# A change to a kernel

A Trainium2 kernel in raw Bass. Each change is traced through the code before it is run; then its result is given, and at the end why.

## The inputs

From the reference program:

~~~python
D_MODEL = 1024
BATCH = 1
SEQ = 512
DEPTH = 1
CHUNK = 64
Q_BLOCK = 128
MEM_LEN = 256
SB_HEADS = 8
SB_HEAD_DIM = 64
SB_W = SB_HEADS * SB_HEAD_DIM
RET_HEADS = 8
RET_QK_DIM = 64
RET_V_DIM = 128
RET_QK_W = RET_HEADS * RET_QK_DIM
RET_V_W = RET_HEADS * RET_V_DIM
ROPE_BASE = 10000.0
IN_SPLITS = (SB_W, SB_W, SB_W, RET_QK_W, RET_QK_W, RET_V_W, RET_V_W, D_MODEL, D_MODEL)
IN_W = sum(IN_SPLITS)
X_HEADS = 4
X_HEAD_DIM = D_MODEL // X_HEADS
N_EXPERTS = 32
TOP_K = 4
D_FF = D_MODEL
SWIGLU_LIMIT = 7.0
SWIGLU_ALPHA = 1.702
EXPERT_BLOCK = 128
NORM_EPS = 1e-5
kernel_name = "hybrid_stickbreak_retention_xattn_moe"
_drawn_inputs = setup_inputs
def setup_inputs(seed: int = 0) -> dict:
    key = jax.random.key(seed)
    ks = jax.random.split(key, 20)
    f32 = jnp.float32
    def w(k, shape, fan_in):
        return jax.random.normal(k, shape, f32) * fan_in ** -0.5
    def gain(k, shape):
        return 1.0 + 0.02 * jax.random.normal(k, shape, f32)
    L = DEPTH
    return {
        "x": jax.random.normal(ks[0], (BATCH, SEQ, D_MODEL), f32),
        "mem": jax.random.normal(ks[1], (BATCH, MEM_LEN, D_MODEL), f32),
        "g_mix": gain(ks[2], (L, D_MODEL)),
        "w_in": w(ks[3], (L, D_MODEL, IN_W), D_MODEL),
        "w_sb_o": w(ks[4], (L, SB_W, D_MODEL), SB_W),
        "w_ret_o": w(ks[5], (L, RET_V_W, D_MODEL), RET_V_W),
        "w_mix_out": w(ks[6], (L, D_MODEL, D_MODEL), D_MODEL),
        "g_xattn": gain(ks[7], (L, D_MODEL)),
        "g_mem": gain(ks[8], (L, D_MODEL)),
        "w_cq": w(ks[9], (L, D_MODEL, D_MODEL), D_MODEL),
        "w_ckv": w(ks[10], (L, D_MODEL, 2 * D_MODEL), D_MODEL),
        "w_co": w(ks[11], (L, D_MODEL, D_MODEL), D_MODEL),
        "g_moe": gain(ks[12], (L, D_MODEL)),
        "w_router": w(ks[13], (L, D_MODEL, N_EXPERTS), D_MODEL),
        "b_router": 0.01 * jax.random.normal(ks[14], (L, N_EXPERTS), f32),
        "w_exp_in": w(ks[15], (L, N_EXPERTS, D_MODEL, 2 * D_FF), D_MODEL),
        "b_exp_in": 0.01 * jax.random.normal(ks[16], (L, N_EXPERTS, 2 * D_FF), f32),
        "w_exp_out": w(ks[17], (L, N_EXPERTS, D_FF, D_MODEL), D_FF),
        "b_exp_out": 0.01 * jax.random.normal(ks[18], (L, N_EXPERTS, D_MODEL), f32),
        "g_final": gain(ks[19], (D_MODEL,)),
    }
def setup_inputs(seed=0):
    import zlib
    import numpy as np
    out = dict(_drawn_inputs(seed))
    spreads = {}
    factors = {'g_xattn': 3.022,
     'g_mem': 4.384,
     'b_exp_in': 37.054,
     'b_exp_out': 42.805,
     'g_final': 8.027,
     'g_moe': 5.034,
     'b_router': 7.202}
    for name, (base, spread) in spreads.items():
        noise = np.random.default_rng([zlib.crc32(name.encode()), seed]).standard_normal(out[name].shape)
        drawn = base * np.exp(spread * noise) if base else spread * noise
        out[name] = __import__('jax').numpy.asarray(drawn.astype(out[name].dtype))
    for name, factor in factors.items():
        out[name] = (out[name] * factor).astype(out[name].dtype)
    return out
~~~

## The kernel

This version passes the check below. Parts that the changes do not touch are left out, as marked.

~~~python
import itertools
from contextlib import ExitStack
import numpy as np
import concourse.bass as bass
from concourse import mybir
ALU = mybir.AluOpType
ACT = mybir.ActivationFunctionType
F32 = mybir.dt.float32
F32R = mybir.dt.float32r
BF16 = mybir.dt.bfloat16
U32 = mybir.dt.uint32
AX = mybir.AxisListType
P = 128
T = 512
TT = T // P
D = 1024
# ... lines 17 to 22 left out
NE = 32
TOPK = 4
# ... lines 25 to 29 left out
GR = 3
CAP = 32 * GR
SMALL = 10
BIG = NE - SMALL
CYCLE = (3, 3, 2)
CYCLES = (NE - 2) // 3
LOW = 64
LAST_ROW = (BIG - 1) * CAP + (SMALL - 1) * LOW
LATE_ROW = LAST_ROW + LOW
# ... lines 39 to 52 left out
EC = W1 + W2
# ... lines 54 to 86 left out
        self.name, self.kind, self.chunks, self.tiles, self.cols, self.owner = spec
# ... lines 88 to 136 left out
def layer_kernel(nc, x, mem, g_mix, w_in, w_sb_o, w_ret_o, w_mix_out, g_xattn, g_mem, w_cq, w_ckv, w_co,
                 g_moe, w_router, b_router, w_exp_in, b_exp_in, w_exp_out, b_exp_out, g_final,
                 c_mats, c_rot, c_dec, c_tok, out):
    slabs, DENSE, outs_total = lay_slabs()
    assert DENSE % RAW == 0
    DP = 2 * DENSE
# ... lines 143 to 149 stand in the diff
            return ctx.enter_context(nc.sbuf_tensor(name, shape, dt))
        def sem(name):
            return ctx.enter_context(nc.semaphore(name))
        dense = ExitStack()
        def early(name, shape, dt=F32):
            return dense.enter_context(nc.sbuf_tensor(name, shape, dt))
        ident = sb("ident", [P, P])[:, :]
        small = sb("small", [P, 100])
        work = sb("work", [P, 15360])
        ps = ctx.enter_context(nc.psum_tensor("ps", [P, 8, 512], F32))
# ... lines 160 to 169 left out
        ring = sb("ring", [P, EC, CH])
        moe = sb("moe", [P, 8192 + 3 * D])
        bias_f = moe[:, 8192:8192 + 3 * D]
        bias_b = sb("bias_b", [P, 2 * D + D], BF16)
# ... lines 174 to 184 left out
        def w_(a, n):
            return work[:, a:a + n]
# ... lines 187 to 195 left out
        cosine, sine = w_(0, T), w_(T, T)
# ... lines 197 to 200 left out
        res = view(8192, TT, D)
        xs2 = view(0, TT, D)
        q_x, k_x, v_x = view(0, KT, T), view(4096, KT, M), view(6144, MT, D)
        mem_nat = view(12288, MT, D)
# ... lines 205 to 213 left out
        h_nat = view(0, TT, D)
        h_t = view(4096, 4, T)
        g_moe_b = w_(7168, D)
        mats2 = view(12288, 4, P)
        before, ones, iota, exp_rows = (mats2[:, n, :] for n in range(4))
        fill = {3: mats2[:, 0, 0:CAP], 2: mats2[:, 1, 0:LOW]}
        logit = view(12800, TT, NE)
        before_b, ones_b = (w_(15104 + 64 * n, 64).bitcast(BF16) for n in range(2))
        sel_b = w_(15232, 64).bitcast(BF16).rearrange("p (t e) -> p t e", t=TT)
        g_moe_c = small[:, 0:8]
        logit_t = work[:, 6656:7168]
        square = w_(0, 4096).rearrange("p (t n) -> p t n", t=8)
        ss_more = xmax
        at = 12928
        names = {}
        for name, n in (("top", 32), ("topi", 32), ("idxf", 16), ("gate", 16), ("gsum", 4), ("grec", 4), ("nmax", 4),
                        ("rk", 16), ("jj", 16), ("rowf", 16), ("rowi", 16), ("oh", 512), ("sel", 128),
# ... lines 231 to 237 stand in the diff
        w_rt = view(6144, KT, NE)
        top = names["top"].rearrange("p (t n) -> p t n", t=TT)
        topi = names["topi"].bitcast(U32).rearrange("p (t n) -> p t n", t=TT)
        idxf = names["idxf"].rearrange("p (t n) -> p t n", t=TT)
        gate = names["gate"].rearrange("p (t n) -> p t n", t=TT)
        rowi, rowj = names["rowi"].bitcast(U32), names["rowj"].bitcast(U32)
        oh = names["oh"].rearrange("p (t k e) -> p t k e", t=TT, k=TOPK)
        oh2 = moe[:, 1792:2304].rearrange("p (t k e) -> p t k e", t=TT, k=TOPK)
        sel = names["sel"].rearrange("p (t e) -> p t e", t=TT)
        rank = names["rank"].rearrange("p (t e) -> p t e", t=TT)
# ... lines 248 to 254 stand in the diff
        holder = moe[0:1, 2816:2816 + NE * NE].rearrange("p (e f) -> p e f", e=NE)
        place = moe[:, 3840:3840 + NE]
        place_n = moe[:, 3872:3872 + NE]
        order_f = moe[0:1, 3904:3904 + NE]
        OB = (BLK - 1) * NE
        ov_ex, ov_pos, ov_c = (names["oh"][0:1, OB * n:OB * n + OB] for n in range(3))
        ov_tab = names["oh"][0:1, 3 * OB:3 * OB + OVER]
        def m_(a, n):
            return moe[:, a:a + n]
        xrows = moe[0:CAP, 0:D]
        def x_t(g):
            return m_(1024, KT * 32 * g).rearrange("p (k n) -> p k n", k=KT)
        def act_t(g):
            return m_(3328, g * 256).rearrange("p (h j s n) -> p h j s n", h=2, j=g, s=4)
        glu_s = m_(1792, GR * 256).rearrange("p (j a n) -> p j a n", j=GR, a=2)
        act_n = m_(2560, GR * 256).rearrange("p (j a n) -> p j a n", j=GR, a=2)
        y_sb = m_(4096, GR * 256).rearrange("p (j n) -> p j n", j=GR)
        pick = m_(4864, TT * CAP // 2).bitcast(BF16).rearrange("p (t n) -> p t n", t=TT)
        pick_f = m_(4096, TT * CAP).rearrange("p (t n) -> p t n", t=TT)
        tok_b = m_(5056, TT).bitcast(BF16).rearrange("p (t c) -> p t c", t=TT)
        idx = moe[0:CAP, 5060:5061].bitcast(U32)
        sel_now, sel_old, sel_last = (sel_c[0:96, n, :] for n in range(3))
        def held(s):
            if s < FIRST:
                return ring[:, s, :] if s < EC else m_(5120 + CH * (s - EC), CH)
            return w_((4096, 6144, 2048)[s - FIRST], CH)
        pick_l = w_(1536, T).rearrange("p (t h n) -> p t h n", t=TT, h=2)
# ... lines 282 to 290 stand in the diff
        o_sb = view(0, TT, D)
        op_h = oph[:, :].rearrange("p (t n) -> p t n", t=KT)
        op_l = opl[:, :].rearrange("p (t n) -> p t n", t=KT)
        op2_h = op2[:, 0:2048].rearrange("p (t n) -> p t n", t=4)
# ... lines 295 to 299 left out
        w_landed = [sem(f"w_landed{n}") for n in range(RAW)]
        w_ring = [sem(f"w_ring{n}") for n in range(FIRST)] + w_landed[0:SLOTS - FIRST]
        w_hi, w_lo, w_used = sem("w_hi"), sem("w_lo"), sem("w_used")
        in_x = [sem(f"in_x{t}") for t in range(TT)]
        in_mats, in_cols, in_rot, in_mem, in_res = (
            sem(n) for n in ("in_mats", "in_cols", "in_rot", "in_mem", "in_res"))
        in_dec = [sem("in_dec0"), sem("in_dec1")]
        in_gmix, in_neg = sem("in_gmix"), sem("in_neg")
        in_moe, in_bias, in_gfin = sem("in_moe"), sem("in_bias"), sem("in_gfin")
        act_chain, dve_chain = sem("act_chain"), sem("dve_chain")
        tile_done = sem("tile_done")
        tile_out = {"act": sem("tile_out_act"), "dve": sem("tile_out_dve")}
        tr_done, op_hi, op_lo = sem("tr_done"), sem("op_hi"), sem("op_lo")
        z_done, soft_raw, soft_done, zc_done, wexp_done, wts_done, o_done, o_hi, o_lo = (
            sem(n) for n in ("z_done", "soft_raw", "soft_done", "zc_done", "wexp_done", "wts_done", "o_done", "o_hi", "o_lo"))
        ln_done, neg_ready, soft_hi, soft_lo = (sem(n) for n in ("ln_done", "neg_ready", "soft_hi", "soft_lo"))
        rot_done, rot_out = sem("rot_done"), sem("rot_out")
        sc_done, sc_out, ro_done, ro_out = (sem(n) for n in ("sc_done", "sc_out", "ro_done", "ro_out"))
        rs_var, rs_sqrt, y_done = sem("rs_var"), sem("rs_sqrt"), sem("y_done")
        n_sq, n_inv, n_sqrt, n_xs = (sem(n) for n in ("n_sq", "n_inv", "n_sqrt", "n_xs"))
        xs_done, xs_max, xs_exp, xs_prob, xt_done, xt_out, xo_done = (
            sem(n) for n in ("xs_done", "xs_max", "xs_exp", "xs_prob", "xt_done", "xt_out", "xo_done"))
        ht_done, ht_out, lg_half, lgt_done, lgt_out, lg_done, gate_exp, rank_in, rank_done, route_done = (
            sem(n) for n in ("ht_done", "ht_out", "lg_half", "lgt_done", "lgt_out", "lg_done", "gate_exp", "rank_in",
                             "rank_done", "route_done"))
        in_rt, rt_ready, in_fill = sem("in_rt"), sem("rt_ready"), sem("in_fill")
        nat_ready, h_stored, b_one, b_hi, b_lo = (sem(n) for n in ("nat_ready", "h_stored", "b_one", "b_hi", "b_lo"))
        tok_ready, pick_ready, idx_done, idx_out, x_in = (
            sem(n) for n in ("tok_ready", "pick_ready", "idx_done", "idx_out", "x_in"))
        sel_ready, sel_used, xt_made, xt_kept, s_ready, lin_ready, act_ready = (
            sem(n) for n in ("sel_ready", "sel_used", "xt_made", "xt_kept", "s_ready", "lin_ready", "act_ready"))
        bias_turn, at_made, at_kept, y_third, y_kept, y_stored, order_ready = (
            sem(n) for n in ("bias_turn", "at_made", "at_kept", "y_third", "y_kept", "y_stored", "order_ready"))
# ... lines 333 to 342 stand in the diff
                if s.chunk0 <= g < s.chunk0 + s.chunks:
                    break
            half, name = g - s.chunk0, s.name
            order = list(slabs)
# ... lines 347 to 355 left out
        def expert_chunk(e, c):
            if c < W1:
                return w_exp_in[0, bass.ds(e, 1), c * P:(c + 1) * P, :].rearrange("o p n -> p (o n)")
            q = c - W1
            return w_exp_out[0, bass.ds(e, 1), 2 * P * q:2 * P * q + 2 * P, :].rearrange("o (p a) n -> p (o a n)", a=2)
        UP0 = DP + W1
        UPS, DOWNS = DP + W1 - W2, DP + W1 + EC
        LAST = DP + NE * EC
# ... lines 364 to 369 left out
            def wait(self):
                self.eng.wait_ge(self.s, self.n)
        def pair_out_act(act, p):
            act.wait_ge(o_done, 4 * p + 4)
            nc.scalar.activation(op2_h[:, p, :], ps[:, 6, :], ACT.Copy).then_inc(o_hi, 1)
        def cross_hi(act, hd):
            for dt in range(2):
                act.wait_ge(xo_done, 2 * hd + dt + 1)
                nc.scalar.activation(op_h[:, 2 * hd + dt, :], ps[:, 6 + dt, :], ACT.Copy).then_inc(op_hi, 1)
# ... lines 379 to 398 left out
        def _(sp):
# ... lines 400 to 430 left out
            def refill(e, c, k, turn=0):
                sp.wait_ge(w_used, turn + (DP + k - SLOTS + 1))
# ... lines 433 to 450 left out
            with sp.If(n > 0):
                sp.wait_ge(row_used, (TT - 1) * TOPK)
                with sp.Fori(0, OVER) as j:
                    with sp.If(j < n):
                        b = sp.value_load(table[0:1, bass.ds(j, 1)], min_val=0, max_val=OB - 1)
                        sp.wait_ge(w_used, j * EC + (DP + NE * EC))
# ... lines 457 to 464 left out
        def _(pool):
            pool.dma_start(ident, c_mats[0]).then_inc(in_mats, 16)
# ... lines 467 to 494 left out
            pool.dma_start(mats2, c_mats[4:8].rearrange("c p n -> p c n")).then_inc(in_moe, 16)
# ... lines 496 to 501 left out
            for r in range(3):
                rows = slice(32 * r, 32 * r + 32)
                pool.dma_start(bias_f[rows, 0:2 * D], b_exp_in[0]).then_inc(in_bias, 16)
                pool.dma_start(bias_f[rows, 2 * D:3 * D], b_exp_out[0]).then_inc(in_bias, 16)
            pool.wait_ge(in_bias, 96)
            nc.gpsimd.tensor_scalar(bias_f[0:96, D:2 * D], bias_f[0:96, D:2 * D], 1.0, None, ALU.add).then_inc(b_one, 1)
            pool.wait_ge(in_rt, 32)
            nc.gpsimd.tensor_tensor(w_rt, w_rt, g_moe_c.unsqueeze(2).to_broadcast([P, KT, NE]), ALU.mult).then_inc(rt_ready, 1)
# ... lines 510 to 513 left out
            pool.dma_start(mats2[:, 0:2, :], c_mats[8:10].rearrange("c p n -> p c n")).then_inc(in_fill, 16)
            def gather_rows(g):
                pool.indirect_dma_start(out=xrows[0:32 * g, :], out_offset=None, in_=h_rows,
                                        in_offset=bass.IndirectOffsetOnAxis(ap=idx[0:32 * g, :], axis=0),
                                        bounds_check=T - 1, oob_is_err=False).then_inc(x_in, 16)
            def expert_at(n):
                return pool.value_load(order[0:1, bass.ds(n, 1)], min_val=0, max_val=NE - 1)
            def bias_of(dst, e):
                nc.gpsimd.tensor_copy(dst, exp_rows[0:96, bass.ds(e, 1)].to_broadcast([96, 32])).then_inc(sel_ready, 1)
# ... lines 523 to 531 left out
            pool.wait_ge(idx_out, 1)
# ... lines 533 to 535 left out
            def step(p, old, e, g):
                pool.wait_ge(xt_made, p + 2)
                pool.wait_ge(idx_out, p + 2)
# ... lines 539 to 542 left out
            step(0, 0, 1, CYCLE[0])
            step(1, 1, expert_at(2), CYCLE[1])
            with pool.Fori(0, CYCLES - 1) as m:
                four = [expert_at(m * 3 + (2 + i)) for i in range(4)]
                for i in range(3):
                    step(m * 3 + (2 + i), four[i], four[i + 1], CYCLE[(i + 2) % 3])
            four = [expert_at(NE - 3 + i) for i in range(3)]
            step(NE - 3, four[0], four[1], CYCLE[2])
            pool.wait_ge(sel_used, NE - 1)
            bias_on(four[1], four[2])
            bias_of(sel_last, four[2])
            pool.wait_ge(w_used, DP + up_chunk(NE - 1, W1))
            pool.wait_ge(gl_made, 1)
            pool.wait_ge(y_stored, (NE - 2) * 64)
            def early_row(u):
# ... lines 558 to 576 stand in the diff
                pool.wait_ge(at_made, NE)
                nc.gpsimd.memset(xrows, 0.0).then_inc(zero_ready, 1)
                pool.wait_ge(zero_stored, 16)
                with pool.Fori(0, OVER) as j:
                    with pool.If(j < n):
                        b = pool.value_load(table[0:1, bass.ds(j, 1)], min_val=0, max_val=OB - 1)
                        pool.wait_ge(xt_made, j + NE)
                        pool.wait_ge(idx_out, j + NE)
                        pool.wait_ge(sel_used, j + (NE + 1))
# ... lines 586 to 592 stand in the diff
                        pool.wait_ge(over_used, u - ROWS + 1)
                    pool.indirect_dma_start(out=y_rows[u % ROWS], out_offset=None, in_=y_over,
                                            in_offset=bass.IndirectOffsetOnAxis(ap=rowj[:, u:u + 1], axis=0)
                                            ).then_inc(row_in[u % ROWS], 16)
# ... lines 597 to 603 stand in the diff
            def split(g):
                slot = g % SPL
                c = g // 2
                if g % 2 == 0:
                    act.wait_ge(w_landed[c % RAW], 16 * (c // RAW + 1))
                if g >= SPL:
                    act.wait_ge(w_used, g - SPL + 1)
                nc.scalar.activation(wh[:, slot, :], raw[:, c % RAW, g % 2 * PC:(g % 2 + 1) * PC], ACT.Copy).then_inc(w_hi, 1)
# ... lines 612 to 663 left out
            def fill_out(name, dst, t, nth):
# ... lines 665 to 669 left out
                nc.scalar.activation(dst[:, t, :], ps[:, 7, :], ACT.Copy).then_inc(tile_out["act"], 1)
# ... lines 671 to 712 left out
            for h in range(HEADS):
# ... lines 714 to 717 left out
                for t in range(TT):
                    act.wait_ge(ro_out, 4 * h + t + 1)
                    yv = y_r[:, t, h * P:(h + 1) * P]
                    nc.scalar.activation(yv, yv, ACT.Copy, scale=rs[:, t:t + 1]).then_inc(y_done, 1)
# ... lines 722 to 740 left out
            for k in range(KT):
                act.wait_ge(tile_out["dve"], (slabs["ro0"].out0 if k < 4 else slabs["ro1"].out0 - 4) + k + 1)
                nc.scalar.activation(op_h[:, k, :], m_sb[:, k, :], ACT.Copy).then_inc(op_hi, 1)
# ... lines 744 to 769 left out
            for part in range(3):
                if part:
                    act.wait_ge(b_lo, part)
                nc.scalar.activation(bias_b[0:96 - 32 * part, :], bias_f[0:96 - 32 * part, :], ACT.Copy).then_inc(b_hi, 1)
# ... lines 774 to 780 left out
            def router_tile(k):
# ... lines 782 to 784 left out
                nc.scalar.activation(h_t[:, k % 4, :], ps[:, ROUTER_BANK[k], :], ACT.Copy).then_inc(ht_out, 1)
# ... lines 786 to 802 left out
            nc.scalar.activation(logit_t, ps[:, 4, :], ACT.Copy).then_inc(lgt_out, 1)
# ... lines 804 to 807 left out
            for t in range(TT):
                ins = nc.scalar.activation(gate[:, t, :], top[:, t, 0:TOPK], ACT.Exp, bias=names["nmax"][:, t:t + 1],
# ... lines 810 to 812 left out
            def x_keep(n, g):
                act.wait_ge(xt_made, n + 1)
                nc.scalar.activation(x_t(g).rearrange("p (b k) n -> p b k n", b=2),
                                     ps[:, 6:8, 0:4 * CAP].rearrange("p b (k n) -> p b k n", k=4)[:, :, :, 0:32 * g], ACT.Copy).then_inc(xt_kept, 1)
# ... lines 817 to 819 left out
                    act.wait_ge(act_ready, n)
                nc.scalar.activation(glu_s[:, 0:g], ps[:, 0:g, 0:256].rearrange("p j (n a) -> p j a n", a=2), ACT.Silu,
                                     scale=ALPHA).then_inc(s_ready, 1)
            def act_keep(n, g):
# ... lines 824 to 836 stand in the diff
                for s in range(4):
                    act.dma_start(rows[bass.ds(c, 1), s, :, :, :].rearrange("o t j d -> t (o j) d"),
                                  y_sb[32 * s:32 * s + 32, 0:g, :]).then_inc(y_stored, 16)
            def y_place(n, g, r, down_end, first=False):
                y_evict(n, g, down_end, None if first else n)
                if g > 2:
                    y_send(n, g, y_big, BIG - 1, r)
                else:
                    y_send(n, g, y_small, SMALL - 1, r - BIG)
# ... lines 846 to 850 left out
            x_keep(2, CYCLE[0])
            y_place(0, groups(0), 0, DOWNS, first=True)
            act_keep(1, groups(1))
            def step(p, m, i):
                gate_silu(p, CYCLE[i])
                x_keep(p + 1, CYCLE[(i + 1) % 3])
                y_place(p - 1, CYCLE[i - 1], sorted_place(m, i - 1) if i else m + (BIG - 1), p * EC + (DOWNS - EC))
                act_keep(p, CYCLE[i])
# ... lines 859 to 868 stand in the diff
            x_keep(3, CYCLE[1])
            y_place(1, groups(1), 1, EC + DOWNS)
            act_keep(2, CYCLE[0])
            step(3, 0, 1)
# ... lines 873 to 881 left out
            with act.If(n > 0):
                act.wait_ge(zero_ready, 1)
                act.dma_start(y_over.rearrange("(c p) d -> p c d", p=CAP),
                              xrows.unsqueeze(1).to_broadcast([CAP, NC - NE, D])).then_inc(zero_stored, 16)
                with act.Fori(0, OVER) as j:
                    with act.If(j < n):
                        b = act.value_load(table[0:1, bass.ds(j, 1)], min_val=0, max_val=OB - 1)
# ... lines 889 to 895 stand in the diff
                act.wait_ge(last_used, t + 1)
                nc.scalar.activation(junk, res[:, t, :], ACT.Square,
                                     accum_out=ss[:, t:t + 1]).then_inc(n_sq, 1)
                act.wait_ge(n_inv, 8 + t)
                nc.scalar.activation(rstd[:, t:t + 1], rstd[:, t:t + 1], ACT.Sqrt).then_inc(n_sqrt, 1)
        @block.vector
        def _(dve):
# ... lines 903 to 922 left out
            def norm_scale(xv, dst, tiles, acc, rs, sq_n, inv_n):
                dve.wait_ge(n_sq, sq_n)
                chain(nc.vector.tensor_scalar(rs, acc, 1.0 / D, EPS, ALU.mult, ALU.add))
# ... lines 926 to 1008 left out
            def normed(g):
                bank = ps[:, g % 2, :].rearrange("p (t n) -> p t n", t=TT)
# ... lines 1011 to 1099 left out
            for n in range(2):
# ... lines 1101 to 1104 left out
                if n == 0:
                    for part in range(2):
                        rows = slice(0, 64 - 32 * part)
                        dve.wait_ge(b_hi, part + 1)
                        nc.vector.tensor_tensor(bias_f[rows, :], bias_f[rows, :], bias_b[rows, :], ALU.subtract).then_inc(b_lo, 1)
# ... lines 1110 to 1141 left out
            nc.vector.tensor_copy(sel_b, sel).then_inc(rank_in, 1)
# ... lines 1143 to 1150 left out
            def choose(c, g, table=None):
                table = fill[g] if table is None else table
                nc.vector.tensor_tensor(pick[:, :, 0:32 * g], table.unsqueeze(1).to_broadcast([P, TT, 32 * g]),
                                        slots[:, :, bass.ds(c, 1)].to_broadcast([P, TT, 32 * g]), ALU.is_equal).then_inc(pick_ready, 1)
# ... lines 1155 to 1157 left out
            nc.vector.tensor_tensor(pick_f, fill[GR].unsqueeze(1).to_broadcast([P, TT, CAP]),
                                    slots[:, :, 0:1].to_broadcast([P, TT, CAP]), ALU.is_equal).then_inc(pick_ready, 1)
            nc.vector.tensor_copy(tok_b, names["tokf"].rearrange("p (t c) -> p t c", t=TT)).then_inc(tok_ready, 1)
            choose(1, groups(1))
            def index(n, g):
                dve.wait_ge(idx_done, n)
                nc.vector.tensor_scalar(idx[0:32 * g, :], ps[0:32 * g, 3, 0:1], float(2 * T), None, ALU.add).then_inc(idx_out, 1)
# ... lines 1165 to 1187 left out
            nc.vector.tensor_copy(by_three[:, :, 2:3], order_f[:, BIG:NE].unsqueeze(2)).then_inc(order_ready, 1)
# ... lines 1189 to 1232 left out
            def place_rows():
# ... lines 1234 to 1243 left out
                chain(nc.vector.tensor_scalar(small_, rowf, float((BIG - 1) * CAP), None, ALU.is_ge))
                chain.wait()
                chain(nc.vector.scalar_tensor_tensor(small_, rowf, float(LATE_ROW), small_, ALU.is_lt, ALU.mult))
                chain.wait()
                chain(nc.vector.scalar_tensor_tensor(own, small_, float(LOW - CAP), rk, ALU.mult, ALU.add))
# ... lines 1249 to 1262 left out
                apart, tmp_l = names["apart"], names["tmpl"]
                def set_apart(gates, rows):
                    chain(nc.vector.tensor_tensor(tmp_l, g16, apart, ALU.mult))
                    chain.wait()
                    chain(nc.vector.tensor_tensor(g16, g16, tmp_l, ALU.subtract))
                    chain(nc.vector.tensor_reduce(names[gates], tmp_l.rearrange("p (t k) -> p t k", t=TT), AX.X, ALU.add))
                    chain.wait()
                    chain(nc.vector.tensor_tensor(tmp_l, rowf, apart, ALU.mult))
                    chain.wait()
                    chain(nc.vector.tensor_tensor(rowf, rowf, tmp_l, ALU.subtract))
                    chain(nc.vector.tensor_reduce(names[rows], tmp_l.rearrange("p (t k) -> p t k", t=TT), AX.X, ALU.add))
                    chain.wait()
                for first, gates, rows in ((LATE_ROW, "glate", "rlate"), (LAST_ROW, "glast", "rlast")):
                    chain(nc.vector.tensor_scalar(apart, rowf, float(first), None, ALU.is_ge))
# ... lines 1277 to 1291 stand in the diff
                chain(nc.vector.scalar_tensor_tensor(rowf, names["idxf"], float(CAP), rk, ALU.mult, ALU.add))
                for j in range(2, BLK):
                    chain(nc.vector.scalar_tensor_tensor(jj, rk, float(CAP * j), jj, ALU.is_ge, ALU.add))
                    chain.wait()
                chain(nc.vector.scalar_tensor_tensor(rowf, jj, float(CAP * (NE - 1)), rowf, ALU.mult, ALU.add))
                chain.wait()
                chain(nc.vector.tensor_scalar(rowf, rowf, float(-NE * CAP), 0.0, ALU.add, ALU.max))
                chain.wait()
                chain(nc.vector.tensor_copy(rowj, rowf))
            def overflow():
# ... lines 1302 to 1305 left out
                for j in range(BLK - 1):
                    chain(nc.vector.tensor_scalar(ov_ex[:, j * NE:(j + 1) * NE], cnt[0:1, :], float(CAP * (j + 1)), None, ALU.is_gt))
                chain.wait()
                chain(nc.vector.tensor_tensor_scan(ov_pos, ov_ex, ov_ex, 0.0, ALU.add, ALU.bypass))
                chain(nc.vector.tensor_copy(ov_c[:, 0:P], iota[0:1, 0:P]))
                chain(nc.vector.tensor_scalar(ov_c[:, P:OB], iota[0:1, 0:OB - P], float(P), None, ALU.add))
                chain.wait()
                chain(nc.vector.tensor_tensor(ov_c, ov_c, ov_ex, ALU.mult))
                chain(nc.vector.tensor_scalar(ov_tab, iota[0:1, 0:OVER], 1.0, None, ALU.add))
                chain.wait()
                for a, b in ((0, 9), (9, OVER)):
                    ov_eq = work[0:1, 0:(b - a) * OB].rearrange("p (i c) -> p i c", i=b - a)
                    shape = [1, b - a, OB]
                    chain(nc.vector.tensor_tensor(ov_eq, ov_pos.unsqueeze(1).to_broadcast(shape),
                                                  ov_tab[:, a:b].unsqueeze(2).to_broadcast(shape), ALU.is_equal))
                    chain.wait()
                    chain(nc.vector.tensor_tensor(ov_eq, ov_eq, ov_c.unsqueeze(1).to_broadcast(shape), ALU.mult))
# ... lines 1323 to 1339 left out
            index(2, CYCLE[0])
            choose(expert_at(3), CYCLE[1])
            overflow()
            swiglu(1, groups(1), EC + UPS)
            dve.wait_ge(x_in, 32)
            index(3, CYCLE[1])
            choose(expert_at(4), CYCLE[2])
            place_rows()
            with dve.Fori(0, CYCLES - 1) as m:
                for i in range(3):
                    swiglu(m * 3 + (2 + i), CYCLE[i], m * 3 * EC + ((2 + i) * EC + UPS))
                    dve.wait_ge(x_in, m * 48 + (16 * i + 48))
                    index(m * 3 + (4 + i), CYCLE[(i + 2) % 3])
                    choose(expert_at(m * 3 + (5 + i)), CYCLE[i])
            swiglu(NE - 3, CYCLE[0], (NE - 3) * EC + UPS)
            dve.wait_ge(x_in, (NE - 2) * 16)
            index(NE - 1, CYCLE[2])
            swiglu(NE - 2, CYCLE[1], (NE - 2) * EC + UPS)
            swiglu(NE - 1, CYCLE[2], (NE - 1) * EC + UPS)
            dve.wait_ge(route_done, 2)
            n = dve.value_load(n_over, min_val=0, max_val=OVER)
            def add_row(u):
                t, k = divmod(u, TOPK)
                dve.wait_ge(row_in[u], 16)
                if k:
                    dve.wait_ge(row_used, u)
                nc.vector.scalar_tensor_tensor(res[:, t, :], y_rows[u], gate[:, t, k:k + 1], res[:, t, :],
# ... lines 1367 to 1376 stand in the diff
                with dve.Fori(0, OVER) as j:
                    with dve.If(j < n):
                        b = dve.value_load(table[0:1, bass.ds(j, 1)], min_val=0, max_val=OB - 1)
                        choose(b + NE, GR, iota[:, 0:CAP])
                        dve.wait_ge(x_in, j * 16 + (NE - 1) * 16)
                        index(j + NE, GR)
                        swiglu(j + NE, GR, j * EC + (LAST + W1))
                for u in range(TT * TOPK):
                    dve.wait_ge(row_in[u % ROWS], 16 * (u // ROWS + 2))
                    if u:
                        dve.wait_ge(over_used, u)
                    if u == 0:
                        dve.wait_ge(row_used, (TT - 1) * TOPK)
                    nc.vector.scalar_tensor_tensor(res[:, u // TOPK, :], y_rows[u % ROWS], g2[:, u:u + 1],
# ... lines 1391 to 1398 stand in the diff
            def last_rstd(t):
                dve.wait_ge(n_sq, 19 + t)
                chain(nc.vector.tensor_scalar(rstd[:, t:t + 1], ss[:, t:t + 1], 1.0 / D, EPS, ALU.mult, ALU.add))
                chain.wait()
# ... lines 1403 to 1421 left out
        def _(pe):
# ... lines 1423 to 1502 left out
            def less_soft(u):
                p, kb = UNITS[u]
                pe.wait_ge(soft_lo, u + 1)
                for hh in range(2):
                    for b in range(3, kb - 1, -1):
                        n = T - P * b
                        for part in soft_parts(hh, b):
                            ins = nc.tensor.matmul(ps[:, 2 * (u % RING) + hh, P * (b - kb):P * (b - kb) + n],
                                                   neg_from_r if b == kb else neg_ones_r, part, start=False, stop=True,
                                                   skip_group_check=True)
# ... lines 1513 to 1658 left out
            def index(n, g, first=False):
                pe.wait_ge(pick_ready, n + 1)
                if not first:
                    pe.wait_ge(idx_out, n - 1)
# ... lines 1663 to 1690 left out
            def up(n, g, sel, first=False, over=None):
# ... lines 1692 to 1695 left out
                pe.wait_ge(sel_ready, sel)
                for j in range(g):
                    for s in range(4):
                        ins = nc.tensor.matmul(ps[32 * s:32 * s + 32, j, :], sel_now, b_in[:, s, :, :], start=True, stop=False,
                                               tile_position=(0, 32 * s), skip_group_check=True)
# ... lines 1701 to 1712 left out
            def down(n, g, sel, first=False, over=None):
                pe.wait_ge(at_kept, n + 1)
                if not first:
                    pe.wait_ge(y_kept, n)
                pe.wait_ge(sel_ready, sel)
                for j in range(g):
                    for s in range(4):
                        ins = nc.tensor.matmul(y_bank(s, j), sel_old, b_out[:, s, :], start=(j % 2 == 0), stop=False,
                                               tile_position=(0, 32 * s), skip_group_check=True)
                ins.then_inc(sel_used, 1)
                at = act_t(g)
                for q in range(W2):
                    w = chunk_in(None if over is not None else down_chunk(n, q), over, W1 + q).rearrange("p (a s n) -> p a s n", a=2, s=4)
                    for a in range(2):
                        for j in range(g):
                            for s in range(4):
                                ins = nc.tensor.matmul(y_bank(s, j), at[:, a, j, q, :], w[:, a, s, :], start=False,
                                                       stop=(q == W2 - 1 and a == 1), tile_position=(0, 32 * s),
                                                       skip_group_check=True)
                    ins.then_inc(w_used, 1)
            def last_down():
                pe.wait_ge(at_kept, NE)
                pe.wait_ge(sel_ready, 2 * NE)
                def bank(h, j):
                    return ps[64 * h + 32 * j:64 * h + 32 * j + 32, 7, :]
                for h in range(2):
                    for j in range(2):
                        ins = nc.tensor.matmul(bank(h, j), sel_last, bias_b[0:96, 2 * D + 512 * h:2 * D + 512 * h + 512], start=True,
                                               stop=False, tile_position=(0, 64 * h + 32 * j), skip_group_check=True)
                ins.then_inc(sel_used, 1)
                at = act_t(2)
                for q in range(W2):
                    w = chunk_in(down_chunk(NE - 1, q)).rearrange("p (a h n) -> p a h n", a=2, h=2)
                    for a in range(2):
                        for h in range(2):
                            for j in range(2):
                                ins = nc.tensor.matmul(bank(h, j), at[:, a, j, q, :], w[:, a, h, :], start=False,
                                                       stop=(q == W2 - 1 and a == 1), tile_position=(0, 64 * h + 32 * j),
                                                       skip_group_check=True)
                    ins.then_inc(w_used, 1)
# ... lines 1753 to 1760 stand in the diff
                    rows = slice(64 * h, 64 * h + 64)
                    nc.tensor.matmul(ps[:, 2 * t + h, :], gate_l[rows, t * P:(t + 1) * P], y_last[rows, :],
                                     start=True, stop=False, skip_group_check=True)
            def gated_rows(t, n, rows, stop=False):
                for h in range(2):
                    ins = nc.tensor.matmul(ps[:, 2 * t + h, :], gate_d[n], rows[:, 512 * h:512 * h + 512],
                                           start=False, stop=stop, skip_group_check=True)
                return ins
# ... lines 1769 to 1785 stand in the diff
            for k in range(KT):
                for t in range(TT):
                    ins = nc.tensor.matmul(ps[:, 6 + k // 4, k % 4 * CAP:(k % 4 + 1) * CAP], h_nat[:, t, k * P:(k + 1) * P], pick_f[:, t, :],
                                           start=(t == 0), stop=(t == TT - 1))
# ... lines 1790 to 1794 left out
            index(2, CYCLE[0])
# ... lines 1796 to 1798 left out
            index(3, CYCLE[1])
            down(0, groups(0), 2, first=True)
            act_turn(1, groups(1), 3)
            def step(p, i, to_index=True):
                up(p, CYCLE[i], p * 2 + 1)
                x_turn(p + 1)
                if to_index:
                    index(p + 2, CYCLE[(i + 2) % 3])
                down(p - 1, groups(p - 1), p * 2)
                act_turn(p, CYCLE[i], p + 2)
            for p in range(2, NE - 2):
                step(p, (p - 2) % 3)
            step(NE - 2, 1, to_index=False)
# ... lines 1812 to 1821 stand in the diff
            with pe.If(n > 0):
                with pe.Fori(0, OVER) as j:
                    with pe.If(j < n):
                        index(j + NE, GR)
                        x_turn(j + NE)
                        up(j + NE, GR, j * 2 + (2 * NE + 1), over=j)
                        act_turn(j + NE, GR, j + (NE + 1))
                        down(j + NE, GR, j * 2 + (2 * NE + 2), over=j)
                pe.wait_ge(over_used, TT * TOPK)
# ... lines 1831 to 1846 left out
def kernel(**inputs):
# ... lines 1848 to 1853 left out
    for name, a in given.items():
        arrays[f"in_{name}"] = a
        args.append(nc.dram_tensor(f"in_{name}", a.shape, mybir.dt.from_np(a.dtype), kind="ExternalInput").ap())
# ... lines 1857 to 1860 left out
~~~

## The check

Each version is built for the chip and then run in the instruction-level simulator with its race detector on. The run must end, and the outputs must be finite and agree with the reference within bounds. A version can fail by a data race, a semaphore race, a deadlock, NaN or inf, wrong values, a read of memory that it has not written, or a refusal by the build. The simulator fills memory that was never written with NaN and refuses most reads of bytes that still belong to an earlier tile. The race detector takes semaphore waits and drains, with what follows from them, as order. Queue order serves between TensorE's matmuls and transposes, except in the row-tile case below; on another engine it does not order a compute instruction's write after an earlier compute instruction's read, whatever the distance. It also counts as data races, when nothing orders them, two engines on one PSUM bank and 32-partition quadrant, reads included; two matmuls from different row tiles of one tiling mode into one bank and quadrant; and two Pool instructions in which different Q7 cores both read or both write the same 16 partitions, the cores being counted from each operand's start partition. A wait on an engine's compute instruction covers its earlier compute instructions. Most reads of SBUF or PSUM bytes last written under another tensor's name are refused, padding included.

## Change 1, to the kernel above

~~~diff
--- before.py
+++ after.py
@@ -143,7 +143,6 @@
     h_rows = nc.dram_tensor("h_rows", [T, D], F32, kind="Internal").ap()
     y_main = nc.dram_tensor("y_main", [LAST_ROW, D], F32, kind="Internal").ap()
     y_big, y_small = y_main[0:(BIG - 1) * CAP, :], y_main[(BIG - 1) * CAP:LAST_ROW, :]
-    y_late = nc.dram_tensor("y_late", [CAP, D], F32, kind="Internal").ap()
     y_over = nc.dram_tensor("y_over", [(NC - NE) * CAP, D], F32, kind="Internal").ap()
     with ExitStack() as ctx:
         def sb(name, shape, dt=F32):
@@ -231,7 +230,7 @@
                         ("rank", 128), ("slot", 128), ("cnt", 32), ("slots", TT * NC), ("brt", 32), ("tabi", 32),
                         ("nov", 1), ("tokf", 2 * TT),
                         ("jm", 16), ("gate2", 16), ("rowj", 16), ("key", 32), ("ord", 32), ("base", 32), ("shift", 32),
-                        ("apart", 16), ("glast", 4), ("rlast", 4), ("glate", 4), ("rlate", 4), ("rowl", 4), ("tmpl", 16)):
+                        ("apart", 16), ("glast", 4), ("rlast", 4), ("glate", 4), ("rlate", 4), ("tmpl", 16)):
             names[name] = w_(at, n)
             at += n
         assert at <= 15104
@@ -248,7 +247,6 @@
         slot = names["slot"].rearrange("p (t e) -> p t e", t=TT)
         slots = names["slots"].rearrange("p (t c) -> p t c", t=TT)
         table = names["tabi"][0:1, :].bitcast(U32)
-        rowl = names["rowl"].bitcast(U32)
         order = names["ord"][0:1, :].bitcast(U32)
         n_over = names["nov"][0:1, :].bitcast(U32)
         larger = moe[:, 1792:1792 + NE * NE].rearrange("p (e f) -> p e f", e=NE)
@@ -282,9 +280,10 @@
         gate_l = m_(5120, T)
         y_last = m_(5632, 512)
         junk = m_(0, D)
-        late = [m_(6144, D), m_(9216, D), m_(10240, D), w_(4096, D)]
-        gate_d = [names["oh"][:, P * t:P * t + P] for t in range(TT)] + [
-            mats2[:, 0, :], mats2[:, 1, :], names["sel"], names["rank"]]
+        pick_30 = w_(0, TT * GR * P).rearrange("p (t j s n) -> p t j s n", t=TT, j=GR, s=4)
+        gate_30 = m_(9216, GR * T).rearrange("p (j n) -> p j n", j=GR)
+        y_30 = m_(6144, GR * 256).rearrange("p (j n) -> p j n", j=GR)
+        gate_d = [names["oh"][:, P * k:P * k + P] for k in range(TOPK)]
         y_rows = [w_(0, D), w_(D, D)] + [ring[:, s, D * a:D * a + D] for s in range(6, 12) for a in range(2)] + [
             m_(7168, D), m_(8192, D)]
         g_fin_b = w_(5120, D)
@@ -333,10 +332,10 @@
         row_in = [sem(f"row_in{n}") for n in range(TT * TOPK)]
         row_used, f_last = sem("row_used"), sem("f_last")
         zero_ready, zero_stored, pool_turn, over_used = (sem(n) for n in ("zero_ready", "zero_stored", "pool_turn", "over_used"))
-        late_in = [sem(f"late_in{n}") for n in range(TT)]
         last_used, diag_ready = sem("last_used"), sem("diag_ready")
         zero_x = sem("zero_x")
-        pickl_ready, gl_made, gl_kept, last_done = (sem(n) for n in ("pickl_ready", "gl_made", "gl_kept", "last_done"))
+        pickl_ready, gl_made, gl_kept, last_done, strip_done = (
+            sem(n) for n in ("pickl_ready", "gl_made", "gl_kept", "last_done", "strip_done"))
         stored = [sem("stored0"), sem("stored1")]
         def dense_source(g):
             for s in slabs.values():
@@ -558,19 +557,12 @@
                 pool.indirect_dma_start(out=y_rows[u], out_offset=None, in_=y_main,
                                         in_offset=bass.IndirectOffsetOnAxis(ap=rowi[:, u:u + 1], axis=0)
                                         ).then_inc(row_in[u], 16)
-            def late_row(t):
-                pool.indirect_dma_start(out=late[t], out_offset=None, in_=y_late,
-                                        in_offset=bass.IndirectOffsetOnAxis(ap=rowl[:, t:t + 1], axis=0),
-                                        bounds_check=CAP - 1, oob_is_err=False).then_inc(late_in[t], 16)
             for u in range(FIRST_ROWS):
                 early_row(u)
             pool.wait_ge(at_kept, NE)
             pool.dma_start(g_fin_b, g_final.partition_broadcast(P)).then_inc(in_gfin, 16)
             for u in range(FIRST_ROWS, (TT - 1) * TOPK):
                 early_row(u)
-            pool.wait_ge(y_stored, (NE - 1) * 64)
-            for t in range(TT - 1):
-                late_row(t)
             pool.wait_ge(route_done, 2)
             n = pool.value_load(n_over, min_val=0, max_val=OVER)
             with pool.If(n > 0):
@@ -586,7 +578,7 @@
                         bias_of(sel_now, b % NE)
                         bias_of(sel_old, b % NE)
                         gather_rows(GR)
-                pool.wait_ge(y_stored, n * 64 + (NE - 1) * 64)
+                pool.wait_ge(y_stored, n * 64 + (NE - 2) * 64)
                 pool.sem_inc(pool_turn, 1)
                 for u in range(TT * TOPK):
                     if u >= ROWS:
@@ -597,7 +589,6 @@
                 pool.wait_ge(over_used, TT * TOPK)
             for u in range((TT - 1) * TOPK, TT * TOPK):
                 early_row(u)
-            late_row(TT - 1)
         @block.scalar
         def _(act):
             chain = Chain(act, act_chain)
@@ -824,13 +815,13 @@
                 act.wait_ge(at_made, n + 1)
                 nc.scalar.activation(act_t(g).rearrange("p h j s n -> p h (j s n)"), ps[:, 6:8, 0:g * P], ACT.Copy,
                                      scale=1.0 / ALPHA).then_inc(at_kept, 1)
-            def y_evict(n, g, down_end, stores):
+            def y_evict(n, g, down_end, stores, y=y_sb):
                 act.wait_ge(w_used, down_end)
                 if stores is not None:
                     act.wait_ge(y_stored, stores * 64)
                 if g > 2:
-                    nc.scalar.activation(y_sb[:, 2, :], ps[:, 5, 0:256], ACT.Copy).then_inc(y_third, 1)
-                nc.scalar.activation(y_sb[:, 0:2, :], ps[:, 4, :].rearrange("p (j n) -> p j n", j=2), ACT.Copy).then_inc(y_kept, 1)
+                    nc.scalar.activation(y[:, 2, :], ps[:, 5, 0:256], ACT.Copy).then_inc(y_third, 1)
+                nc.scalar.activation(y[:, 0:2, :], ps[:, 4, :].rearrange("p (j n) -> p j n", j=2), ACT.Copy).then_inc(y_kept, 1)
             def y_send(n, g, dst, tiles, c):
                 act.wait_ge(y_kept, n + 1)
                 rows = dst.rearrange("(c j t) (s d) -> c s t j d", c=tiles, t=32, s=4)
@@ -859,10 +850,11 @@
             def last_step(p):
                 gate_silu(p, CYCLE[2])
                 act.wait_ge(gl_made, 1)
-                nc.scalar.activation(gate_l, ps[:, 6, :], ACT.Copy).then_inc(gl_kept, 1)
-                y_evict(p - 1, CYCLE[1], p * EC + (DOWNS - EC), p - 1)
+                nc.scalar.activation(gate_l, ps[:, 2, :], ACT.Copy).then_inc(gl_kept, 1)
+                nc.scalar.activation(gate_30[:, 0, :], ps[:, 3, :], ACT.Copy).then_inc(gl_kept, 1)
+                nc.scalar.activation(gate_30[:, 1:3, :], ps[:, 6:8, :], ACT.Copy).then_inc(gl_kept, 1)
+                y_evict(p - 1, CYCLE[1], p * EC + (DOWNS - EC), None, y_30)
                 act_keep(p, CYCLE[2])
-                y_send(p - 1, CYCLE[1], y_late, 1, 0)
                 act.wait_ge(w_used, LAST)
                 nc.scalar.activation(y_last, ps[:, 7, :], ACT.Copy).then_inc(y_kept, 1)
             gate_silu(2, CYCLE[0])
@@ -889,7 +881,7 @@
                         x_keep(j + NE, GR)
                         gate_silu(j + NE, GR)
                         act_keep(j + NE, GR)
-                        y_evict(j + NE, GR, j * EC + (LAST + EC), j + (NE - 1))
+                        y_evict(j + NE, GR, j * EC + (LAST + EC), j + (NE - 2))
                         y_send(j + NE, GR, y_over, NC - NE, b)
             act.preload_act_table_set("sqrt_and_others")
             for t in range(TT):
@@ -1277,15 +1269,20 @@
                     chain.wait()
                     set_apart(gates, rows)
                 chain(nc.vector.tensor_copy(rowi, rowf))
-                chain(nc.vector.tensor_scalar(tmp_l[:, 0:TT], names["rlate"], float(LATE_ROW), 8192.0, ALU.is_lt, ALU.mult))
-                chain.wait()
-                chain(nc.vector.scalar_tensor_tensor(rowl, names["rlate"], float(-LATE_ROW), tmp_l[:, 0:TT], ALU.add, ALU.add))
+                chain(nc.vector.tensor_scalar(names["rlate"], names["rlate"], float(-LATE_ROW), None, ALU.add))
                 chain(nc.vector.tensor_scalar(names["rlast"], names["rlast"], float(-LAST_ROW), None, ALU.add))
                 chain.wait()
                 for t in range(TT):
                     chain(nc.vector.tensor_tensor(pick_l[:, t, :, :], iota[:, 0:LOW].unsqueeze(1).to_broadcast([P, 2, LOW]),
                                                   names["rlast"][:, t:t + 1].unsqueeze(2).to_broadcast([P, 2, LOW]), ALU.is_equal))
-                chain.wait()
+                slots_30 = iota[:, 0:CAP].rearrange("p (j n) -> p j n", j=GR).unsqueeze(2).to_broadcast([P, GR, 4, 32])
+                for t in range(TT):
+                    chain(nc.vector.tensor_tensor(pick_30[:, t, :, :, :], slots_30, names["rlate"][:, t:t + 1].unsqueeze(2).unsqueeze(3)
+                                                  .to_broadcast([P, GR, 4, 32]), ALU.is_equal))
+                chain.wait()
+                for t in range(TT):
+                    part = pick_30[:, t, :, :, :].rearrange("p j s n -> p (j s n)")
+                    chain(nc.vector.tensor_scalar(part, part, names["glate"][:, t:t + 1], None, ALU.mult))
                 for t in range(TT):
                     ins = nc.vector.tensor_scalar(pick_l[:, t, :, :], pick_l[:, t, :, :], names["glast"][:, t:t + 1], None, ALU.mult)
                 ins.then_inc(pickl_ready, 1)
@@ -1367,10 +1364,8 @@
                                                ALU.mult, ALU.add).then_inc(row_used, 1)
             def diagonal(n, column):
                 nc.vector.tensor_scalar(gate_d[n], ident, column, None, ALU.mult).then_inc(diag_ready, 1)
-            for t in range(TT):
-                diagonal(t, names["glate"][:, t:t + 1])
             for k in range(TOPK):
-                diagonal(TT + k, gate[:, TT - 1, k:k + 1])
+                diagonal(k, gate[:, TT - 1, k:k + 1])
             for u in range((TT - 1) * TOPK):
                 add_row(u)
             with dve.If(n > 0):
@@ -1391,8 +1386,10 @@
                                                    res[:, u // TOPK, :], ALU.mult, ALU.add).then_inc(over_used, 1)
                 dve.wait_ge(over_used, TT * TOPK)
             def add_last(t):
-                dve.wait_ge(last_done, t + 1)
-                if t < TT - 1:
+                if t == TT - 1:
+                    dve.wait_ge(last_done, 1)
+                else:
+                    dve.wait_ge(strip_done, 4 * TT)
                     dve.wait_ge(row_used, TOPK * (t + 1))
                 nc.vector.tensor_tensor(res[:, t, :], ps[:, 2 * t:2 * t + 2, :].rearrange("p a n -> p (a n)"), res[:, t, :],
                                         ALU.add).then_inc(last_used, 1)
@@ -1753,8 +1750,12 @@
             def gates_turn():
                 pe.wait_ge(pickl_ready, 1)
                 pe.wait_ge(at_kept, NE - 1)
+                pe.wait_ge(idx_out, NE - 1)
                 for t in range(TT):
-                    ins = nc.tensor.transpose(ps[:, 6, t * P:(t + 1) * P], pick_l[:, t, :, :].rearrange("p h n -> p (h n)"), ident)
+                    nc.tensor.transpose(ps[:, 2, t * P:(t + 1) * P], pick_l[:, t, :, :].rearrange("p h n -> p (h n)"), ident)
+                for j, bank in enumerate((3, 6, 7)):
+                    for t in range(TT):
+                        ins = nc.tensor.transpose(ps[:, bank, t * P:(t + 1) * P], pick_30[:, t, j, :, :].rearrange("p s n -> p (s n)"), ident)
                 ins.then_inc(gl_made, 1)
             def own_rows(t):
                 for h in range(2):
@@ -1769,17 +1770,27 @@
             def all_own_rows():
                 for t in range(TT):
                     own_rows(t)
+            def rows_30():
+                for turn in range(4):
+                    if turn:
+                        pe.wait_ge(strip_done, 4 * turn)
+                    for s in range(4):
+                        t = (s + turn) % TT
+                        rows = slice(32 * s, 32 * s + 32)
+                        for j in range(GR):
+                            ins = nc.tensor.matmul(ps[:, 2 * t + s // 2, s % 2 * 256:s % 2 * 256 + 256],
+                                                   gate_30[rows, j, t * P:(t + 1) * P], y_30[rows, j, :], start=False,
+                                                   stop=turn == 3 and j == GR - 1 and t < TT - 1,
+                                                   tile_position=(32 * s, 0), skip_group_check=True)
+                        ins.then_inc(strip_done, 1)
             def last_rows():
-                pe.wait_ge(diag_ready, TT + TOPK)
-                for t in range(TT - 1):
-                    pe.wait_ge(late_in[t], 16)
-                    gated_rows(t, t, late[t], stop=True).then_inc(last_done, 1)
+                rows_30()
+                pe.wait_ge(diag_ready, TOPK)
                 for k in range(TOPK):
                     u = (TT - 1) * TOPK + k
                     pe.wait_ge(row_in[u], 16)
-                    gated_rows(TT - 1, TT + k, y_rows[u])
-                pe.wait_ge(late_in[TT - 1], 16)
-                gated_rows(TT - 1, TT - 1, late[TT - 1], stop=True).then_inc(last_done, 1)
+                    ins = gated_rows(TT - 1, k, y_rows[u], stop=(k == TOPK - 1))
+                ins.then_inc(last_done, 1)
             pe.wait_ge(tok_ready, 1)
             pe.wait_ge(nat_ready, TT)
             pe.wait_ge(pick_ready, 1)
@@ -1812,10 +1823,11 @@
             up(NE - 1, CYCLE[2], 2 * NE - 1)
             gates_turn()
             down(NE - 2, CYCLE[1], 2 * NE - 2)
-            pe.wait_ge(gl_kept, 1)
+            pe.wait_ge(gl_kept, 3)
             act_turn(NE - 1, CYCLE[2], NE)
             last_down()
             pe.wait_ge(y_kept, NE)
+            pe.wait_ge(y_third, BIG)
             all_own_rows()
             pe.wait_ge(route_done, 2)
             n = pe.value_load(n_over, min_val=0, max_val=OVER)
~~~

### Trace

1. The hunks in order:
- `y_late` goes from DRAM, and `rowl` goes from `names` with its bitcast view.
- `late` goes. New: `pick_30` (work 0:1536), `gate_30` (moe 9216:10752), `y_30` (moe 6144:6912). `gate_d` shrinks to four 128-column blocks of `oh`.
- Semaphore `late_in` goes and `strip_done` comes.
- Pool loses `late_row` and the wait `(NE - 1) * 64`. The overflow wait becomes `n * 64 + (NE - 2) * 64`.
- Act: `y_evict` takes a destination. `last_step` copies banks 2, 3 and 6:8, and drops the send of tile 30. Overflow `stores` becomes `j + (NE - 2)`.
- DVE: `rlate` is shifted, `pick_30` is built and scaled, there are four diagonals, and `add_last` has new waits.
- PE: `gates_turn` fills banks 2, 3, 6, 7. `rows_30` is new, `last_rows` is rewritten, and in the last hunk the waits are `gl_kept` 3 and `y_third` BIG.

2. Does `pick_30` land on live bytes? Work 0:1536 lies under `h_nat` and `ov_eq`. The PE products reading `h_nat` precede the ups that `swiglu(1)` waits for. `dve.wait_ge(x_in, 32)` stands before `place_rows()`, and those gathers read `h_rows`, stored from `h_nat`; the pool's `h_stored` wait is in left-out lines. `pick_l` at 1536:2048 already had this need. `ov_eq` is DVE's own, and `place_rows` has several `chain.wait()` before the new writes. The next writer is `y_rows[0]` and `y_rows[1]` (work 0:2048), after `pool.wait_ge(gl_made, 1)`. That increment sits on the last transpose, the thirteenth-to-sixteenth reading `pick_30` block 2, and so covers every read.

3. The DVE construction. `rlate` was finished inside `set_apart`, ending in a wait. It is shifted in place, then `chain.wait()`. The comparison takes `iota` as j, s, n with s stepping 0, against a broadcast scalar: shape [P,3,4,32], three free dimensions. The Trainium skill counts three 3-D patterns for a two-input op, with channels counted separately, so this fits. Both `pick_l` and `pick_30` comparisons precede one `chain.wait()`, then come the multiplies by `glate` and `glast`. `pickl_ready` is on the last one and covers the earlier chained ones. A token with no late row has `rlate` = -LATE_ROW and matches nothing.

4. Could `gate_30` or `y_30` overwrite weights still needed? CH is 2048 from the spacing of `held`, and EC is 12. `held` gives slots 12, 13, 14 = moe 5120, 7168, 9216 and slots 15, 16, 17 in work, 18 in all. The order is up0, up1, down0, and so on, so `swiglu(31)` waits for DP+376. Up 31 is chunks 368..375, slots 8..15 if chunk modulo 18. Down 30 is 376..379, slots 16, 17, 0, 1; down 31 is slots 2..5. That agrees with `y_rows` using ring slots 6..11. Slots 12 and 14 were last read by up 31, before the transposes that raise `gl_made`. Act writes only after that. `y_rows[15]` ends at moe 9216 and `y_last` at 6144, where the new buffers begin; there is no overlap.

5. PSUM in `gates_turn`. Up 31 has g=2, banks 0 and 1, still read by Act and DVE. Bank 2 was up 30's third tile. `at_kept` 31 means that its silu and, through the transposes of the activated product, its swiglu are over. Bank 3 holds the index result, and DVE's `index(31)` is the 31st `idx_out`, matched by `pe.wait_ge(idx_out, NE - 1)`. Banks 6 and 7: Act's step 30 runs `x_keep(31)`, then `act_keep(30)`, so `at_kept` 31 covers both. Down 30 writes banks 4 and 5 meanwhile. `act_turn(31)` reuses 6 and 7 after `gl_kept` 3, and there are exactly three increments. Each bank gets 4×128 = 512 fp32.

6. Is there a cycle? PE waits for `at_kept` 31, which needs down 29, already issued. Act's `last_step` makes its three copies before waiting for w_used DP+380 (p=31: 372+DP+20-12), the end of down 30. PE reaches that without `gl_kept`. DVE's `index(31)` precedes `swiglu(30)`. Nothing loops.

7. Counts. Sends are for tiles 0..29, 30 × 64; pool's early wait is (NE-2)*64. Overflow trip 0 waits for 30 sends, trip j for j+30, pool for n+30; these agree. `y_kept` reaches 31 with tile 30 and 32 with `y_last`. `y_third`: the cycles give 20 big tiles in 2..31, and with tiles 0 and 1 big, BIG = 22, all by tile 30. `groups` itself is in left-out lines, but `y_kept` 32 on the same engine comes after them anyway. `diag_ready` gets four increments and PE waits for four.

8. Layout in `rows_30`. `y_30[32s+n, j, d]` is slot 32j+n, output column 256s+d. Its target is bank 2t+s//2, columns s%2*256. s=3 gives bank 2t+1, columns 256:512. The transposed pick has partition 32s+n and column t*128+token. K is 32 rows on both operands, starting at 32s as `tile_position` says. The values match what the gather did.

9. Do different row tiles meet in one bank? Turn 0: (s,t) = (0,0), (1,1), (2,2), (3,3), banks 0, 2, 5, 7. Turn 1: (0,1), (1,2), (2,3), (3,0), banks 2, 4, 7, 1; bank 2 was s=1 before, and the wait is for `strip_done` 4. Turn 3: (0,3), (1,0), (2,1), (3,2), banks 6, 0, 3, 5, after 12. Four increments a turn, one producer, and no later increment can come before the wait. Same-turn banks are distinct.

10. Strips after `own_rows`: those use 64 rows, so it is another tiling mode, and each strip's rows lie inside the half that wrote its bank. Afterwards 128-row matmuls follow into banks 6 and 7. The race rule given concerns row tiles of one mode; queue order is left for this. The Trainium skill states that MATMULs complete in program order.

11. Accumulation. `own_rows` with `start=True` covers all 512 columns, so the bits are set, and strips with `start=False` add. `stop` is odd: bank 2 (turns 0 and 1) never gets it. The Trainium skill says `last_mm` has no observable effect, and `skip_group_check=True` is on every call. Whether a builder check cares is the remaining doubt.

12. `add_last`. t<3 waits for `strip_done` 16 and reads banks 0..5 while PE adds to 6 and 7. t=3 waits for `last_done` 1, placed on the final k=3 matmul. The calls are in left-out lines; `last_used` t+1 on Act asks for ascending order, which works. In the overflow branch the banks are overwritten; the line after `over_used` that redoes own rows is left out, and moe 5120 upward is not touched by the overflow's x, act or y buffers.

13. Weighing: no fault was found. The riskiest access is the strips from different row tiles sharing a bank, closed by `pe.wait_ge(strip_done, 4 * turn)`. The gate copies over slot 14 are closed by `gl_made`. Residual doubts are the missing `stop` and the change from 64-row to 32-row tiles. The forecast is a pass.

Verdict before the run: it passes the check (chance of passing: 80 in 100).

### Result

The version passed the check.

## Why change 1 passed

A near version failed with a data race:

~~~text
PsumBankConflict: PSUM bank conflict (core 0): PE WRITE(ps) and the earlier PE WRITE(ps) both use PSUM bank 0, partitions 0-31, and nothing orders them: the earlier instruction is PE instruction #9875 and engine PE is only synchronized with PE instructions through #9866. PSUM collision: two Tensor Engine matmuls from different row tiles (stationary operands at SBUF partitions 0 and 32, tiling mode 32x128) write the same PSUM bank quadrant (partitions 0-127 and 0-127) without ordering. The PE array runs different row tiles of one tiling mode concurrently; on trn2 this is NRT error 1004 (PSUM_COLLISION) at 4 or more fp32 columns per matmul and silently wrong sums at 1-2 columns.
[cut]
~~~

From that version to this one (the hunks that bear on the fault; one other is left out):

~~~diff
--- before.py
+++ after.py
@@ -335,5 +335,6 @@
         last_used, diag_ready = sem("last_used"), sem("diag_ready")
         zero_x = sem("zero_x")
-        pickl_ready, gl_made, gl_kept, last_done = (sem(n) for n in ("pickl_ready", "gl_made", "gl_kept", "last_done"))
+        pickl_ready, gl_made, gl_kept, last_done, strip_done = (
+            sem(n) for n in ("pickl_ready", "gl_made", "gl_kept", "last_done", "strip_done"))
         stored = [sem("stored0"), sem("stored1")]
         def dense_source(g):
@@ -1768,16 +1771,19 @@
                 for t in range(TT):
                     own_rows(t)
-            def rows_30(t, stop):
-                for j in range(GR):
+            def rows_30():
+                for turn in range(4):
+                    if turn:
+                        pe.wait_ge(strip_done, 4 * turn)
                     for s in range(4):
+                        t = (s + turn) % TT
                         rows = slice(32 * s, 32 * s + 32)
-                        ins = nc.tensor.matmul(ps[:, 2 * t + s // 2, s % 2 * 256:s % 2 * 256 + 256], gate_30[rows, j, t * P:(t + 1) * P],
-                                               y_30[rows, j, :], start=False, stop=stop and j == GR - 1,
-                                               tile_position=(32 * s, 0), skip_group_check=True)
-                return ins
+                        for j in range(GR):
+                            ins = nc.tensor.matmul(ps[:, 2 * t + s // 2, s % 2 * 256:s % 2 * 256 + 256],
+                                                   gate_30[rows, j, t * P:(t + 1) * P], y_30[rows, j, :], start=False,
+                                                   stop=turn == 3 and j == GR - 1 and t < TT - 1,
+                                                   tile_position=(32 * s, 0), skip_group_check=True)
+                        ins.then_inc(strip_done, 1)
             def last_rows():
-                for t in range(TT - 1):
-                    rows_30(t, True).then_inc(last_done, 1)
-                rows_30(TT - 1, False)
+                rows_30()
                 pe.wait_ge(diag_ready, TOPK)
                 for k in range(TOPK):
~~~

The riskiest place is `rows_30`. Strips `s` = 0 and 1 both write bank `2 * t`, and 2 and 3 both write bank `2 * t + 1`, from different 32-row tiles. The rule, in the message and the PSUM page, is that such writes to one bank and quadrant must be ordered. Queue order does not serve.

The near version ran `for s in range(4)` innermost at a fixed `t`. With t=0, s=0 and s=1 therefore went to bank 0 one after the other with no wait. That fits the message: bank 0, stationary operands at partitions 0 and 32, tiling mode 32x128.

Here `t = (s + turn) % TT` spreads one turn over four banks: 0, 2, 5, 7, then 2, 4, 7, 1, then 4, 6, 1, 3, then 6, 0, 3, 5. Each bank comes up in exactly two turns, under two different strips. `pe.wait_ge(strip_done, 4 * turn)` puts the first strip's completion before the second. Each strip increments once, after its three `j` matmuls, which stay in one row tile. That makes 16 increments, and `dve.wait_ge(strip_done, 4 * TT)` waits for all of them before reading banks 0 to 5.

The final gated matmuls use all 128 rows, another tiling mode. The simulator run accepts them after the strips; no run on a chip is shown.

The trace in hindsight. Step 9 decided it: it listed banks for turns 0, 1 and 3 and found the wait for each new turn. Turn 2, which it skipped, is banks 4, 6, 1, 3 and also distinct. Step 11's doubt, that bank 2 never gets `stop`, holds for banks 1, 2 and 4, and the result settles it for build and simulator. Step 10's change from 64-row to 32-row tiles is settled the same way; a simulator pass says nothing of the chip. Left-out lines carried part of step 2 (the `h_stored` wait), step 4 (slot numbering by chunk modulo 18), step 7 (`groups`), and step 12 (the redone own rows, the `add_last` calls). Where overflow weights land was not traced.

To carry over. When a change adds row-tiled TensorE matmuls that accumulate in shared PSUM banks, list bank against row tile for every trip, and require a wait or an explicit drain wherever a bank and quadrant passes to a different row tile of the same tiling mode.
